# A change to a kernel

A Trainium2 kernel in Tile. Each change is traced through the code before it is run; then its result is given, and at the end why.

## The inputs

From the reference program:

~~~python
D_MODEL = 1024
BATCH = 1
SEQ = 512
DEPTH = 1
DEC_BATCH = 8
DEC_SEQ = 4
PAST_LEN = 2048
PAGE_SIZE = 128
D_MIX = D_MODEL
D_ATTN = D_MIX // 2
D_GMLP = D_MIX - D_ATTN
HEAD_DIM = 64
N_HEADS = D_ATTN // HEAD_DIM
N_KV = 2
GQA = N_HEADS // N_KV
WINDOW = 128
ROPE_THETA = 10000.0
CHUNK = 128
G_DIM = 64
G_HEADS = D_GMLP // G_DIM
D_FF = 2816
EPS = 1e-6
Q_W = N_HEADS * HEAD_DIM
KV_W = N_KV * HEAD_DIM
D_IN = Q_W + 2 * KV_W + 2 * D_GMLP
kernel_name = "hymba_swa_sink_gmlp_macaron_step"
_first_inputs = setup_inputs
_narrow_inputs = setup_inputs
~~~

The reference program's inputs, by name, type and shape:

~~~text
x_prompt: float32 [1, 512, 1024]
x_sample: float32 [8, 4, 1024]
cache_k_win: float32 [1, 8, 128, 2, 64]
cache_v_win: float32 [1, 8, 128, 2, 64]
norm_ffn1: float32 [1, 1024]
ffn1_gate: float32 [1, 1024, 2816]
ffn1_up: float32 [1, 1024, 2816]
ffn1_down: float32 [1, 2816, 1024]
norm_mix: float32 [1, 1024]
w_in: float32 [1, 1024, 1792]
attn_sinks: float32 [1, 8]
gmlp_v_norm: float32 [1, 512]
gmlp_w_s: float32 [1, 8, 128, 128]
gmlp_b_s: float32 [1, 8, 128]
norm_attn_out: float32 [1, 512]
norm_gmlp_out: float32 [1, 512]
w_out: float32 [1, 1024, 1024]
norm_ffn2: float32 [1, 1024]
ffn2_gate: float32 [1, 1024, 2816]
ffn2_up: float32 [1, 1024, 2816]
ffn2_down: float32 [1, 2816, 1024]
norm_final: float32 [1024]
~~~

## The kernel

This version passes the check below.

~~~python
import numpy as np
import concourse.bass as bass
import concourse.tile as tile
from concourse import mybir
F32 = mybir.dt.float32
F32R = mybir.dt.float32r
AF = mybir.ActivationFunctionType
ALU = mybir.AluOpType
PSUM = bass.MemoryType.PSUM
D = 1024
ND = 8
DFF = 2816
NF = 22
NP = 512
NSMP = 32
NT = NP + NSMP
HT = NT // 2
EPS = 1e-6
CHUNKS = [(0, 6), (6, 6), (12, 6), (18, 4)]
P_MM = 113.4
RAW_BUFS = 5
W_BUFS = 5
class Prog:
    def __init__(self, tc, a):
        self.tc = tc
        self.nc = tc.nc
        self.a = a
        self.side = []
        self.credit = 0.0
        self.n3 = 0
        self.deferred = []
    def tick(self, ns):
        self.credit += ns
        while self.side and self.credit >= self.side[0][1]:
            self.credit = 0.0
            self._advance()
    def _advance(self):
        g = self.side[0][0]
        try:
            self.side[0][1] = next(g)
        except StopIteration:
            self.side.pop(0)
    def drain(self):
        while self.side:
            self._advance()
        self.credit = 0.0
    def add_side(self, gen, first=0.0):
        if not self.side:
            self.credit = 0.0
        self.side.append([gen, first])
    def defer(self, holder, fn):
        self.deferred.append(fn)
        self.flush(holder, 2)
    def flush(self, holder, keep=0):
        while self.deferred and ("R" in holder or len(self.deferred) > keep):
            if "R" not in holder:
                self.drain()
            self.deferred.pop(0)()
    def stream(self, units):
        self.units = units
        self.pieces = []
        for ui, (ap, nk) in enumerate(units):
            for c in range(2):
                self.pieces.append((ui, c, nk))
        self.raw = {}
        self.w = {}
        self.next_load = 0
        self.next_hi = 0
        self.next_lo = 0
    def load_one(self, parts=1):
        i = self.next_load
        if i >= len(self.pieces):
            return
        self.next_load += 1
        ui, c, nk = self.pieces[i]
        t = self.p_raw.tile([128, 1024], F32, tag="raw", name=f"raw{i}")
        w = nk * 128 // parts
        for j in range(parts):
            self.nc.sync.dma_start(out=t[:, j * w:(j + 1) * w], in_=self.units[ui][0][:, c, j * w:(j + 1) * w])
        self.raw[i] = t
    def conv_hi(self, parts=1):
        i = self.next_hi
        if i >= len(self.pieces):
            return
        self.next_hi += 1
        w = self.pieces[i][2] * 128 // parts
        h = self.p_w.tile([128, 1024], F32R, tag="wh", name=f"wh{i}")
        for j in range(parts):
            self.nc.scalar.activation(h[:, j * w:(j + 1) * w], self.raw[i][:, j * w:(j + 1) * w], AF.Copy)
        self.w[i] = [h, None]
    def conv_lo(self, parts=1):
        i = self.next_lo
        if i >= len(self.pieces):
            return
        self.next_lo += 1
        w = self.pieces[i][2] * 128 // parts
        l = self.p_w.tile([128, 1024], F32R, tag="wl", name=f"wl{i}")
        for j in range(parts):
            s = slice(j * w, (j + 1) * w)
            self.nc.vector.tensor_tensor(l[:, s], self.raw[i][:, s], self.w[i][0][:, s], op=ALU.subtract)
        self.w[i][1] = l
        del self.raw[i]
        self.load_one()
    def conv_step(self):
        self.conv_lo()
        self.conv_hi()
    def gemm_T(self, acc, piece, off, rhs_h, rhs_l, order, gs=(0, 1)):
        mm = self.nc.tensor.matmul
        wh, wl = self.w[piece]
        n = len(order)
        for i, k in enumerate(order):
            ws = slice((off + k) * 128, (off + k) * 128 + 128)
            first, last = i == 0, i == n - 1
            h, l = rhs_h(k), rhs_l(k)
            for g in gs:
                mm(acc[:, g, :HT], wh[:, ws], h[:, g * HT:(g + 1) * HT], start=first, stop=False)
            for g in gs:
                mm(acc[:, g, :HT], wh[:, ws], l[:, g * HT:(g + 1) * HT], start=False, stop=False)
            for g in gs:
                mm(acc[:, g, :HT], wl[:, ws], h[:, g * HT:(g + 1) * HT], start=False, stop=last)
            self.tick(3 * len(gs) * P_MM)
    def acc(self, name, three=False):
        if three:
            self.n3 += 1
            if self.n3 % 3 == 0:
                return self.p_sp.tile([128, 2, 512], F32, tag="sp", name=name)
        return self.p_acc.tile([128, 2, 512], F32, tag="acc", name=name)
    @staticmethod
    def g2(ap):
        return ap.rearrange("p (g n) -> p g n", g=2)
    def rstat(self, ss, n, tag, holder):
        nc = self.nc
        pss = self.p_ms.tile([128, 8], F32, tag="tr", name=f"pss_{tag}")
        for s in range(5):
            t0 = min(s * 128, NT - 128)
            nc.tensor.matmul(pss[:, s:s + 1], ss[:, t0:t0 + 128], self.ones[:, 0:1], start=True, stop=True)
        nc.tensor.matmul(pss[0:32, 5:6], ss[:, NP:NT], self.ones[:, 0:1], start=True, stop=True)
        var = self.p_st.tile([128, 6], F32, tag="var", name=f"var_{tag}")
        rs = self.p_st.tile([128, 6], F32, tag="rs", name=f"rs_{tag}")
        nc.gpsimd.memset(var[:, 5:6], 1.0)
        nc.vector.tensor_scalar(var[:, 0:5], pss[:, 0:5], 1.0 / n, EPS, op0=ALU.mult, op1=ALU.add)
        nc.vector.tensor_scalar(var[0:32, 5:6], pss[0:32, 5:6], 1.0 / n, EPS, op0=ALU.mult, op1=ALU.add)
        nc.gpsimd.tensor_tensor(rs, var, self.mhalf, op=ALU.pow)
        dg = self.p_st.tile([128, 5, 128], F32, tag="sq", name=f"dg_{tag}")
        nc.vector.tensor_tensor(dg, self.ident[:, None, :].to_broadcast([128, 5, 128]),
                                rs[:, 0:5][:, :, None].to_broadcast([128, 5, 128]), op=ALU.mult)
        holder["rs"] = rs
        yield 3600.0
        b0 = self.p_ms.tile([128, 512], F32, tag="tr", name=f"rb0_{tag}")
        b1 = self.p_ms.tile([128, 512], F32, tag="po", name=f"rb1_{tag}")
        nc.tensor.matmul(b0, self.ones, dg[:, 0:4, :], start=True, stop=True)
        nc.tensor.matmul(b1[:, 0:128], self.ones, dg[:, 4, :], start=True, stop=True)
        R = self.p_st.tile([128, NT], F32, tag="R", name=f"R_{tag}")
        nc.scalar.copy(R[:, 0:NP], b0)
        nc.vector.tensor_copy(R[:, NP:NT], b1[:, 96:128])
        holder["R"] = R
    def sq_acc(self, x_ap, ss, first, tag):
        nc = self.nc
        if first:
            nc.scalar.activation(ss, x_ap, AF.Square)
            return
        n = x_ap.shape[-1]
        sq = self.p_st.tile([128, 5, 128], F32, tag="sq", name=f"sq_{tag}")
        sq = sq.rearrange("p a b -> p (a b)")[:, 0:n]
        nc.scalar.activation(sq, x_ap, AF.Square)
        nc.vector.tensor_tensor(ss, ss, sq, op=ALU.add)
    def split_gain(self, x_ap, gcol, hi, lo):
        nc = self.nc
        nc.vector.tensor_scalar(hi, x_ap, gcol, None, op0=ALU.mult)
        nc.vector.scalar_tensor_tensor(out=lo, in0=x_ap, scalar=gcol, in1=hi, op0=ALU.mult, op1=ALU.subtract)
    def down(self, tag, ci, f0, nf, pc, H, post, final):
        nc = self.nc
        last = ci == len(CHUNKS) - 1
        def add_half(ad, m, gs):
            lo, hi = gs[0] * HT, gs[-1] * HT + HT
            xm = self.x[:, m, lo:hi]
            v = (lambda t: self.g2(t)) if len(gs) == 2 else (lambda t: t)
            src = ad[:, :, :HT] if len(gs) == 2 else ad[:, gs[0], :HT]
            nc.vector.scalar_tensor_tensor(out=v(xm), in0=src, scalar=0.5, in1=v(xm), op0=ALU.mult, op1=ALU.add)
        groups = [(0,), (1,)] if last and final else [(0, 1)]
        for gs in groups:
            for m in range(ND):
                p, off = (pc + m, 0) if nf > 4 else (pc + m // 2, (m % 2) * nf)
                ad = self.acc(f"ad{tag}_{ci}_{m}_{gs[0]}", True)
                self.gemm_T(ad, p, off, lambda k: H[f0 + k][0], lambda k: H[f0 + k][1], range(nf), gs)
                add_half(ad, m, gs)
                if last:
                    if final:
                        final(m, gs[0])
                    else:
                        post(m)
                if nf > 4 or m % 2:
                    self.conv_step()
    def ffn(self, tag, piece0, holder, post, final=None):
        nc = self.nc
        tc = self.tc
        st = {}
        with tc.tile_pool(name=f"h_{tag}", bufs=1) as p_h, tc.tile_pool(name=f"f_{tag}", bufs=2) as p_f:
            H = {}
            pc = piece0
            for ci, (f0, nf) in enumerate(CHUNKS):
                for f in range(f0, f0 + nf):
                    ag = self.acc(f"ag{tag}_{f}", True)
                    self.gemm_T(ag, pc, 0, self.rh, self.rl, range(ND))
                    self.conv_step()
                    s = p_f.tile([128, NT], F32, tag="s", name=f"s{tag}_{f}")
                    def ev_gate(ag=ag, s=s):
                        nc.vector.tensor_tensor(self.g2(s), ag[:, :, :HT], self.g2(holder["R"]), op=ALU.mult)
                        nc.scalar.activation(s, s, AF.Silu)
                    self.defer(holder, ev_gate)
                    pc += 1
                    au = self.acc(f"au{tag}_{f}", True)
                    self.gemm_T(au, pc, 0, self.rh, self.rl, range(ND))
                    self.conv_step()
                    pc += 1
                    H[f] = (p_h.tile([128, NT], F32R, tag="hh", bufs=8, name=f"hh{tag}_{f}"),
                            p_h.tile([128, NT], F32R, tag="hl", bufs=8, name=f"hl{tag}_{f}"))
                    hp = p_f.tile([128, NT], F32, tag="hp", name=f"hp{tag}_{f}")
                    def ev_up(au=au, s=s, hp=hp, h=H[f]):
                        nc.vector.tensor_tensor(s, s, holder["R"], op=ALU.mult)
                        nc.vector.tensor_tensor(self.g2(hp), au[:, :, :HT], self.g2(s), op=ALU.mult)
                        nc.scalar.activation(h[0], hp, AF.Copy)
                        nc.vector.tensor_tensor(h[1], hp, h[0], op=ALU.subtract)
                    self.defer(holder, ev_up)
                self.flush(holder)
                self.down(tag, ci, f0, nf, pc, H, post, final)
                pc += ND if nf > 4 else ND // 2
        return pc
    def rh(self, k):
        return self.xh[:, self.xo[k], :]
    def rl(self, k):
        return self.xl[:, self.xo[k], :]
    def post_norm(self, gains, ss, tag):
        def f(m):
            self.split_gain(self.x[:, m, :], gains[:, m:m + 1], self.rh(m), self.rl(m))
            self.sq_acc(self.x[:, m, :], ss, m == 0, f"{tag}{m}")
        return f
    def mix(self, pc, hold):
        nc = self.nc
        tc = self.tc
        a = self.a
        mm = nc.tensor.matmul
        g2 = self.g2
        from contextlib import ExitStack
        scratch = ExitStack()
        with tc.tile_pool(name="mx", bufs=1) as pm, tc.tile_pool(name="mxr", bufs=2) as pr, scratch:
            pb = scratch.enter_context(tc.tile_pool(name="mxb", bufs=2))
            def big(name):
                return pb.tile([128, 2304], F32, tag="big", name=name)
            rC, rS, maskp, masks, sinkb = self.pre
            kcv = big("kcv")[:, 0:2048].rearrange("p (i b s) -> p i b s", i=2, b=8)
            nc.gpsimd.dma_start(out=kcv, in_=a["kcv"])
            kct, vc = kcv[:, 0], kcv[:, 1]
            qT = pm.tile([128, 4, NT], F32, name="qT")
            yT = qT
            qs = pm.tile([128, 8, 4, 4], F32, name="qs")
            kT = pm.tile([128, NT], F32, name="kT")
            vt = pm.tile([128, 4, 128], F32, name="vt")
            vs = pm.tile([32, 128], F32, name="vs")
            gv = pm.tile([128, 5, 512], F32, name="gv")
            u = pm.tile([128, 4, NT], F32, name="u")
            ssa = self.p_st.tile([128, NT], F32, tag="ss", bufs=1, name="ssa")
            def t544(name):
                return pr.tile([128, NT], F32, tag="t", bufs=5, name=name)
            S = {}
            def exps(so, mx, sink, nh, w, key):
                st = pr.tile([128, 5, 8], F32, tag="smst", bufs=2, name=f"st{key}")
                nm, es, sm, mm_, rd = (st[:, i, :nh] for i in range(5))
                nc.vector.tensor_tensor(mm_, mx, sink, op=ALU.max)
                nc.vector.tensor_scalar(nm, mm_, -1.0, None, op0=ALU.mult)
                nc.vector.tensor_tensor(es, sink, mm_, op=ALU.subtract)
                nc.scalar.activation(es, es, AF.Exp)
                for h in range(nh):
                    nc.scalar.activation(so[:, h, :w], so[:, h, :w], AF.Exp, bias=nm[:, h:h + 1],
                                         accum_out=sm[:, h:h + 1])
                return st
            def norms(so, st, nh, w):
                es, sm, rd = st[:, 1, :nh], st[:, 2, :nh], st[:, 4, :nh]
                nc.vector.tensor_tensor(sm, sm, es, op=ALU.add)
                nc.vector.reciprocal(rd, sm)
                for h in range(nh):
                    nc.vector.tensor_scalar(so[:, h, :w], so[:, h, :w], rd[:, h:h + 1], None, op0=ALU.mult)
            def scores(n, jp):
                q0 = n * 128
                k0 = max(0, q0 - 128)
                w = q0 + 128 - k0
                if jp == 0:
                    S[n] = (big(f"so{n}")[:, 0:2048].rearrange("p (h s) -> p h s", h=8),
                            pr.tile([128, 8], F32, tag="mx", name=f"mx{n}"), w)
                so, mx, w = S[n]
                sp = self.p_sp.tile([128, 2, 512], F32, tag="sp", name=f"sp{n}_{jp}")
                for g in range(2):
                    gs = slice(g * 64, g * 64 + 64)
                    for jj in range(2):
                        j = jp * 2 + jj
                        mm(sp[:, g, jj * 256:jj * 256 + w], qT[gs, j, q0:q0 + 128], kT[gs, k0:k0 + w],
                           start=True, stop=True)
                for g in range(2):
                    for jj in range(2):
                        h = g * 4 + jp * 2 + jj
                        nc.vector.tensor_tensor_reduce(so[:, h, :w], sp[:, g, jj * 256:jj * 256 + w],
                                                       maskp[:, 256 - w:256], scale=0.125, scalar=-3.0e38,
                                                       op0=ALU.add, op1=ALU.max, accum_out=mx[:, h:h + 1])
            def probs(n):
                so, mx, w = S[n]
                S["st", n] = exps(so, mx, sinkb, 8, w, n)
            def pnorm(n):
                so, mx, w = S[n]
                norms(so, S["st", n], 8, w)
            def transp(n, kb, g):
                so, mx, w = S[n]
                tp = self.p_ms.tile([128, 512], F32, tag=("tr", "po")[g], name=f"tp{n}_{kb}_{g}")
                for j in range(4):
                    nc.tensor.transpose(tp[:, j * 128:(j + 1) * 128],
                                        so[:, g * 4 + j, kb * 128:(kb + 1) * 128], self.ident)
                t = t544(f"PT{n}_{kb}_{g}")[:, 0:512]
                nc.scalar.copy(t, tp)
                S["PT", n, kb, g] = t
            def pv(n):
                nkb = S[n][2] // 128
                po = self.p_ms.tile([128, 512], F32, tag="tr", name=f"po{n}")
                for kb in range(nkb):
                    for g in range(2):
                        mm(po[g * 64:(g + 1) * 64, :], vt[:, n - nkb + 1 + kb, g * 64:(g + 1) * 64],
                           S["PT", n, kb, g], start=(kb == 0), stop=(kb == nkb - 1))
                nc.vector.tensor_copy(yT[:, :, n * 128:(n + 1) * 128], po.rearrange("p (j q) -> p j q", j=4))
            def sample_scores1():
                qsv = qs.rearrange("p b j t -> p (b j t)")
                sp = self.p_sp.tile([128, 2, 512], F32, tag="sp", name="sps")
                for b in range(8):
                    for g in range(2):
                        gs = slice(g * 64, g * 64 + 64)
                        mm(sp[:, g, b * 16:(b + 1) * 16], kct[gs, b, :], qsv[gs, b * 16:(b + 1) * 16],
                           start=True, stop=True)
                sT = t544("sT")[:, 0:256].rearrange("p (g k) -> p g k", g=2)
                nc.scalar.copy(sT, sp[:, :, 0:128])
                S["sT"] = sT
            def sample_scores2():
                qsv = qs.rearrange("p b j t -> p (b j t)")
                sT = S["sT"]
                sr = self.p_sp.tile([128, 2, 512], F32, tag="sp", name="srow")
                for g in range(2):
                    gs = slice(g * 64, g * 64 + 64)
                    nc.tensor.transpose(sr[:, g, 0:128], sT[:, g, :], self.ident)
                    mm(sr[:, g, 128:160], qsv[gs, :], kT[gs, NP:NT], start=True, stop=True)
                so = t544("sos")[:, 0:320].rearrange("p (g k) -> p g k", g=2)
                mx = pr.tile([128, 8], F32, tag="mx", name="mxs")
                for g in range(2):
                    nc.vector.tensor_tensor_reduce(so[:, g, :], sr[:, g, 0:160], masks, scale=0.125,
                                                   scalar=-3.0e38, op0=ALU.add, op1=ALU.max,
                                                   accum_out=mx[:, g:g + 1])
                S["s"] = (so, exps(so, mx[:, 0:2], self.cols[:, 40:42], 2, 160, "s"))
            def sample_T():
                so, st = S["s"]
                norms(so, st, 2, 160)
                tp = self.p_ms.tile([128, 512], F32, tag="tr", name="tps")
                for g in range(2):
                    nc.tensor.transpose(tp[:, g * 128:(g + 1) * 128], so[:, g, 0:128], self.ident)
                    nc.tensor.transpose(tp[0:32, 256 + g * 128:256 + (g + 1) * 128], so[:, g, 128:160], self.ident)
                t = t544("PTs")
                nc.vector.tensor_copy(t[:, 0:256], tp[:, 0:256])
                nc.vector.tensor_copy(t[0:32, 256:512], tp[0:32, 256:512])
                S["sPT"] = t
            def sample_pv():
                t = S["sPT"]
                po = self.p_ms.tile([128, 512], F32, tag="po", name="pos")
                for g in range(2):
                    gs = slice(g * 64, g * 64 + 64)
                    mm(po[gs, 0:128], vs[:, gs], t[0:32, 256 + g * 128:384 + g * 128], start=True, stop=False)
                    for b in range(8):
                        mm(po[gs, b * 16:(b + 1) * 16], vc[:, b, gs], t[:, g * 128 + b * 16:g * 128 + (b + 1) * 16],
                           start=False, stop=(b == 7))
                nc.vector.tensor_copy(yT[:, :, NP:NT].rearrange("p j (b t) -> p j b t", b=8),
                                      po[:, 0:128].rearrange("p (b j t) -> p j b t", b=8, j=4))
            def k_out():
                tp = self.p_ms.tile([128, 512], F32, tag="po", name="tpk")
                nc.tensor.transpose(tp[:, 0:128], kT[:, 384:512], self.ident)
                nc.tensor.transpose(tp[0:32, 128:256], kT[:, NP:NT], self.ident)
                ko = t544("ko")[:, 0:256].rearrange("p (g k) -> p g k", g=2)
                nc.vector.tensor_copy(ko[:, 0, :], tp[:, 0:128])
                nc.vector.tensor_copy(ko[0:32, 1, :], tp[0:32, 128:256])
                nc.gpsimd.dma_start(out=a["kwp"], in_=ko[:, 0, :])
                for b in range(8):
                    nc.gpsimd.dma_start(out=a["kws"][b, 124:128, :], in_=ko[b * 4:(b + 1) * 4, 1, :])
            def v_out(part):
                if part == 0:
                    tp = self.p_ms.tile([128, 512], F32, tag="tr", name="tpv")
                    for s in range(4):
                        nc.tensor.transpose(tp[:, s * 128:(s + 1) * 128], vT[:, s * 128:(s + 1) * 128], self.ident)
                    nc.vector.tensor_copy(vt, tp.rearrange("p (s d) -> p s d", s=4))
                    return
                tp = self.p_ms.tile([128, 512], F32, tag="po", name="tpvs")
                nc.tensor.transpose(tp[0:32, 0:128], vT[:, NP:NT], self.ident)
                nc.vector.tensor_copy(vs, tp[0:32, 0:128])
                nc.gpsimd.dma_start(out=a["vwp"], in_=vt[:, 3, :])
                for b in range(8):
                    nc.gpsimd.dma_start(out=a["vws"][b, 124:128, :], in_=vs[b * 4:(b + 1) * 4, :])
            def y_sq(src, ss, tag):
                for i in range(4):
                    self.sq_acc(src[:, i, :], ss, i == 0, f"{tag}{i}")
                yield 0.0
            def y_split():
                for i in range(4):
                    self.split_gain(yT[:, i, :], self.cols[:, 32 + i:33 + i], self.xh[:, 8 + i, :],
                                    self.xl[:, 8 + i, :])
            def y_apply(o, src, gcol, hd):
                R = hd["R"]
                def lo(i):
                    nc.vector.tensor_tensor(self.xl[:, o + i, :], src[:, i, :], self.xh[:, o + i, :],
                                            op=ALU.subtract)
                for i in range(4):
                    nc.vector.scalar_tensor_tensor(out=src[:, i, :], in0=src[:, i, :], scalar=gcol[:, i:i + 1],
                                                   in1=R, op0=ALU.mult, op1=ALU.mult)
                    nc.scalar.activation(self.xh[:, o + i, :], src[:, i, :], AF.Copy)
                    if i:
                        lo(i - 1)
                lo(3)
            def gv_act():
                nc.gpsimd.memset(ssv, 1.0)
                for s in range(5):
                    tn = 128 if s < 4 else 32
                    nc.scalar.activation(gv[:tn, s, :], gv[:tn, s, :], AF.Gelu_apprx_tanh)
                for s in range(5):
                    tn = 128 if s < 4 else 32
                    sqv = t544(f"sqv{s}")
                    nc.scalar.activation(sqv[:tn, 0:512], gv[:tn, s, :], AF.Square, accum_out=ssv[:tn, s:s + 1])
            def gv_norm(wts):
                nc.vector.tensor_scalar(ssv, ssv, 1.0 / 512, EPS, op0=ALU.mult, op1=ALU.add)
                nc.gpsimd.tensor_tensor(rv, ssv, self.mhalf, op=ALU.pow)
                for s in range(5):
                    tn = 128 if s < 4 else 32
                    nc.vector.scalar_tensor_tensor(out=gv[:tn, s, :], in0=gv[:tn, s, :], scalar=rv[:tn, s:s + 1],
                                                   in1=wts["gvg"][:tn, :], op0=ALU.mult, op1=ALU.mult)
                nc.gpsimd.dma_start(out=a["gvp"], in_=gv[:, 3, :])
                nc.gpsimd.dma_start(out=a["gvs"], in_=gv[:32, 4, :])
            def spatial_weights():
                t = big("sgw")
                w = {"gvg": t[:, 0:512], "wst": t[:, 512:1536].rearrange("p (h t) -> p h t", h=8),
                     "bst": t[:, 1536:2048].rearrange("p (i t) -> p i t", i=4),
                     "wss": t[0:32, 2048:2304].rearrange("p (h t) -> p h t", h=8)}
                nc.gpsimd.dma_start(out=w["gvg"], in_=a["gvg"].to_broadcast([128, 512]))
                nc.gpsimd.dma_start(out=w["wst"], in_=a["wst"])
                nc.gpsimd.dma_start(out=w["wss"], in_=a["wss"])
                for e in range(2):
                    nc.gpsimd.dma_start(out=w["bst"][e * 64:(e + 1) * 64],
                                        in_=a["bs"][e:e + 1].to_broadcast([64, 4, 128]))
                for n, q in (("wst", 128), ("wss", 32)):
                    nc.gpsimd.affine_select(out=w[n], in_=w[n], pattern=[[0, 8], [1, q]], base=0,
                                            channel_multiplier=-1, compare_op=ALU.is_ge, fill=0.0)
                return w
            def spatial(w, mt):
                for i in range(4):
                    mp = self.p_ms.tile([128, 512], F32, tag="tr", name=f"mp{i}")
                    msp = self.p_ms.tile([128, 512], F32, tag="po", name=f"msp{i}")
                    for c in range(4):
                        for e in range(2):
                            h = 2 * i + e
                            mm(mp[e * 64:(e + 1) * 64, c * 128:(c + 1) * 128], gv[:, c, h * 64:(h + 1) * 64],
                               w["wst"][:, h, :], start=True, stop=True)
                    for e in range(2):
                        h = 2 * i + e
                        mm(msp[e * 64:(e + 1) * 64, 0:32], gv[0:32, 4, h * 64:(h + 1) * 64], w["wss"][:, h, :],
                           start=True, stop=True)
                    nc.vector.tensor_tensor(mt[:, i, 0:NP].rearrange("p (c t) -> p c t", c=4),
                                            mp.rearrange("p (c t) -> p c t", c=4),
                                            w["bst"][:, i:i + 1, :].to_broadcast([128, 4, 128]), op=ALU.add)
                    nc.vector.tensor_tensor(mt[:, i, NP:NT].rearrange("p (b t) -> p b t", b=8),
                                            msp[:, 0:32].rearrange("p (b t) -> p b t", b=8),
                                            w["bst"][:, i:i + 1, 0:4].to_broadcast([128, 8, 4]), op=ALU.add)
                    yield 1000.0
            def u_gelu(j):
                nc.scalar.activation(u[:, j, :], u[:, j, :], AF.Gelu_apprx_tanh)
            def mixing():
                sample_scores1()
                yield 600.0
                v_out(0)
                yield 200.0
                k_out()
                yield 500.0
                scores(0, 0)
                yield 500.0
                v_out(1)
                yield 800.0
                sample_scores2()
                yield 800.0
                scores(0, 1)
                yield 1500.0
                sample_T()
                probs(0)
                yield 1500.0
                sample_pv()
                yield 300.0
                scores(1, 0)
                yield 1300.0
                scores(1, 1)
                pnorm(0)
                yield 2000.0
                for n in range(4):
                    for kb in range(S[n][2] // 128):
                        for g in range(2):
                            transp(n, kb, g)
                            yield 500.0
                    if n < 3:
                        probs(n + 1)
                    else:
                        gv_act()
                        S["gelu"] = 1
                        for j in range(4):
                            if ("u", j) in S:
                                u_gelu(j)
                    yield 500.0
                    pv(n)
                    if n < 2:
                        yield 300.0
                        scores(n + 2, 0)
                        yield 1300.0
                        scores(n + 2, 1)
                        yield 1500.0
                    else:
                        yield 3000.0
                    if n < 3:
                        pnorm(n + 1)
                    if n == 2:
                        w = spatial_weights()
                    yield 1500.0
                gv_norm(w)
                yield from y_sq(yT, ssa, "a")
                y_split()
                yield 5000.0
                mt = big("mt")[:, 0:2176].rearrange("p (i t) -> p i t", i=4)
                yield from spatial(w, mt)
                yield from self.rstat(ssa, 512, "a", hold_a)
                S["mt"] = mt
                yield 0.0
            def gmlp_tail():
                mt = S["mt"]
                for i in range(4):
                    nc.vector.tensor_tensor(u[:, i, :], u[:, i, :], mt[:, i, :], op=ALU.mult)
                ssg = self.p_st.tile([128, NT], F32, tag="ss", bufs=1, name="ssg")
                yield from y_sq(u, ssg, "g")
                yield 4500.0
                yield from self.rstat(ssg, 512, "g", hold_g)
                y_apply(4, u, self.cols[:, 36:40], hold_g)
            ssv = pm.tile([128, 6], F32, name="ssv")
            rv = pm.tile([128, 6], F32, name="rv")
            hold_a = {}
            hold_g = {}
            CR, SR = rC, rS
            vT = t544("vT")
            kq = [("k", 0), ("q", 0), ("q", 1), ("q", 2), ("q", 3), ("v", 0)]
            def ev_z(i, kind, j, ac):
                R = hold["R"]
                if i == 0:
                    nc.vector.tensor_tensor(CR, rC, R, op=ALU.mult)
                    nc.vector.tensor_tensor(SR, rS, R, op=ALU.mult)
                if kind == "v":
                    nc.vector.tensor_tensor(g2(vT), ac[:, :, :HT], g2(R), op=ALU.mult)
                    return
                rot = t544(f"rot{i}")
                for b in range(4):
                    nc.scalar.copy(g2(rot[b * 32:(b + 1) * 32, :]), ac[(b ^ 1) * 32:(b ^ 1) * 32 + 32, :, :HT])
                zc = t544(f"zc{i}")
                nc.vector.tensor_tensor(g2(zc), ac[:, :, :HT], g2(CR), op=ALU.mult)
                nc.vector.tensor_tensor(rot, rot, SR, op=ALU.mult)
                if kind == "k":
                    nc.vector.tensor_tensor(kT, zc, rot, op=ALU.add)
                else:
                    nc.vector.tensor_tensor(qT[:, j, 0:NP], zc[:, 0:NP], rot[:, 0:NP], op=ALU.add)
                    nc.vector.tensor_tensor(qs[:, :, j, :],
                                            zc[:, NP:NT].rearrange("p (b t) -> p b t", b=8),
                                            rot[:, NP:NT].rearrange("p (b t) -> p b t", b=8), op=ALU.add)
            for i, (kind, j) in enumerate(kq):
                ac = self.acc(f"z{kind}{j}", True)
                self.gemm_T(ac, pc, 0, self.rh, self.rl, range(ND))
                pc += 1
                self.conv_step()
                self.defer(hold, lambda i=i, kind=kind, j=j, ac=ac: ev_z(i, kind, j, ac))
            self.flush(hold)
            R = hold["R"]
            rs = hold["rs"]
            def tok_gemm(out, s, p):
                t0, tn = s * 128, (128 if s < 4 else 32)
                for k in range(ND):
                    wh, wl = self.w[p + k // 4]
                    ws = slice((k % 4) * 256, (k % 4) * 256 + 256)
                    oo = out[:tn, 0, 0:256]
                    xh, xl = self.xh[:, k, t0:t0 + tn], self.xl[:, k, t0:t0 + tn]
                    mm(oo, xh, wh[:, ws], start=(k == 0), stop=False)
                    mm(oo, xh, wl[:, ws], start=False, stop=False)
                    mm(oo, xl, wh[:, ws], start=False, stop=(k == ND - 1))
                    self.tick(3 * 107.0)
            self.add_side(mixing(), 2000.0)
            for gh in range(2):
                for s in range(5):
                    ac = self.acc(f"zg{gh}{s}")
                    tok_gemm(ac, s, pc)
                    tn, col = (128, rs[:, s:s + 1]) if s < 4 else (32, rs[0:32, 5:6])
                    nc.vector.tensor_scalar(gv[:tn, s, gh * 256:(gh + 1) * 256], ac[:tn, 0, 0:256], col, None,
                                            op0=ALU.mult)
                self.conv_step()
                self.conv_step()
                pc += 2
            S["gv"] = 1
            for j in range(4):
                ac = self.acc(f"zu{j}")
                self.gemm_T(ac, pc, 0, self.rh, self.rl, range(ND))
                pc += 1
                nc.vector.tensor_tensor(g2(u[:, j, :]), ac[:, :, :HT], g2(R), op=ALU.mult)
                S["u", j] = 1
                if "gelu" in S:
                    u_gelu(j)
                self.conv_step()
            self.drain()
            self.add_side(gmlp_tail())
            self.xo = [0, 1, 2, 3, 8, 9, 10, 11]
            for half in range(2):
                yo = 8 if half == 0 else 4
                for m in range(ND):
                    if half == 1 and m == 0:
                        self.drain()
                        ss2 = self.p_st.tile([128, NT], F32, tag="ss", bufs=1, name="ss2")
                        post = self.post_norm(self.cols[:, 16:24], ss2, "n3")
                    ac = self.acc(f"o{half}{m}", True)
                    self.gemm_T(ac, pc + m // 2, (m % 2) * 4, lambda k: self.xh[:, yo + k, :],
                                lambda k: self.xl[:, yo + k, :], range(4))
                    xm = self.x[:, m, :]
                    if half == 0:
                        t = t544(f"oa{m}")
                        nc.vector.tensor_tensor(g2(t), ac[:, :, :HT], g2(hold_a["R"]), op=ALU.mult)
                        nc.vector.tensor_tensor(xm, xm, t, op=ALU.add)
                    else:
                        nc.vector.tensor_tensor(g2(xm), ac[:, :, :HT], g2(xm), op=ALU.add)
                    if half == 1:
                        post(m)
                    if m % 2:
                        self.conv_step()
                pc += 4
        return pc, ss2
    def run(self):
        nc = self.nc
        tc = self.tc
        a = self.a
        P = 128
        units = []
        for l in (1, 2):
            for ci, (f0, nf) in enumerate(CHUNKS):
                for f in range(f0, f0 + nf):
                    units.append((a[f"wgu{l}"][f], 8))
                for mp in range(4 if nf > 4 else 2):
                    units.append((a[f"wd{l}_{ci}"][mp], nf if nf > 4 else 2 * nf))
            if l == 1:
                for i in range(7):
                    units.append((a["win"][i], 8))
                for i in range(4):
                    units.append((a["wout"][i], 8))
        self.stream(units)
        from contextlib import ExitStack
        with ExitStack() as ctx:
            pool = lambda name, bufs, **k: ctx.enter_context(tc.tile_pool(name=name, bufs=bufs, **k))
            self.p_c = pool("const", 1)
            self.p_raw = pool("raw", RAW_BUFS)
            self.p_w = pool("w", W_BUFS)
            self.p_st = pool("st", 2)
            self.p_acc = pool("acc", 2, space=PSUM)
            self.p_sp = pool("sp", 1, space=PSUM)
            self.p_ms = pool("ms", 1, space=PSUM)
            ctx.enter_context(tc.manual_schedule())
            self.x = self.p_c.tile([128, ND, NT], F32, name="x")
            self.xh = self.p_c.tile([128, 12, NT], F32R, name="xh")
            self.xl = self.p_c.tile([128, 12, NT], F32R, name="xl")
            self.xo = list(range(ND))
            self.cols = self.p_c.tile([128, 48], F32, name="cols")
            self.ident = self.p_c.tile([128, 128], F32, name="ident")
            nc.scalar.dma_start(out=self.cols, in_=a["cols"])
            self.load_one(2)
            for k in range(ND):
                nc.sync.dma_start(out=self.x[:, k, :], in_=a["x"][:, k, :])
                if k == 3:
                    self.load_one()
            for _ in range(RAW_BUFS - 2):
                self.load_one()
            nc.gpsimd.dma_start(out=self.ident, in_=a["ident"])
            self.ones = self.p_c.tile([128, 128], F32, name="ones")
            nc.vector.memset(self.ones, 1.0)
            self.mhalf = self.p_c.tile([128, 6], F32, name="mhalf")
            nc.vector.memset(self.mhalf, -0.5)
            p_pre = pool("pre", 1)
            self.pre = []
            for n, w in (("rope_c", NT), ("rope_s", NT), ("mask_p", 256), ("mask_s", 160), ("sinks", 8)):
                t = p_pre.tile([128, w], F32, name=f"pre_{n}")
                src = a["sinks"].to_broadcast([128, 8]) if n == "sinks" else a[n]
                nc.gpsimd.dma_start(out=t, in_=src)
                self.pre.append(t)
            nc.gpsimd.dma_start(out=a["kws"][:, 0:124, :], in_=a["kc"][:, 4:128, :])
            nc.gpsimd.dma_start(out=a["vws"][:, 0:124, :], in_=a["vcr"][:, 4:128, :])
            ss = self.p_st.tile([128, NT], F32, tag="ss", bufs=1, name="ss0")
            self.conv_hi(2)
            for k in range(ND):
                g = self.cols[:, k:k + 1]
                nc.scalar.activation(self.rh(k), self.x[:, k, :], AF.Copy, scale=g)
                if k == 0:
                    self.conv_lo(2)
                nc.vector.scalar_tensor_tensor(out=self.rl(k), in0=self.x[:, k, :], scalar=g, in1=self.rh(k),
                                               op0=ALU.mult, op1=ALU.subtract)
                if k == 4:
                    self.conv_hi()
            self.conv_lo()
            for k in range(ND):
                self.sq_acc(self.x[:, k, :], ss, k == 0, f"n1{k}")
                if k == 4:
                    self.conv_hi()
            self.conv_step()
            self.conv_step()
            h1 = {}
            self.add_side(self.rstat(ss, D, "n1", h1), 9500.0)
            ss1 = self.p_st.tile([128, NT], F32, tag="ss", bufs=1, name="ss1")
            pc = self.ffn("a", 0, h1, self.post_norm(self.cols[:, 8:16], ss1, "n2"))
            h2 = {}
            self.add_side(self.rstat(ss1, D, "n2", h2), 4500.0)
            pc, ss2 = self.mix(pc, h2)
            h3 = {}
            self.add_side(self.rstat(ss2, D, "n3", h3), 4500.0)
            ss3 = self.p_st.tile([128, NT], F32, tag="ss", bufs=1, name="ss3")
            def fin(m, g):
                self.sq_acc(self.x[:, m, g * HT:(g + 1) * HT], ss3[:, g * HT:(g + 1) * HT], m == 0, f"fin{m}{g}")
                if m == ND - 1:
                    gen = self.final_norm(ss3, g)
                    if g == 0:
                        self.add_side(gen, 1500.0)
                    else:
                        self.drain()
                        for _ in gen:
                            pass
            self.ffn("b", pc, h3, None, fin)
    def final_norm(self, ss, g):
        nc = self.nc
        t0 = g * HT
        offs = [0, 128, HT - 128]
        pss = self.p_ms.tile([128, 512], F32, tag="tr", name=f"pssf{g}")
        for s, o in enumerate(offs):
            nc.tensor.matmul(pss[:, s:s + 1], ss[:, t0 + o:t0 + o + 128], self.ones[:, 0:1], start=True, stop=True)
        var = self.p_st.tile([128, 6], F32, tag="var", name=f"varf{g}")
        rs = self.p_st.tile([128, 6], F32, tag="rs", name=f"rsf{g}")
        nc.vector.tensor_scalar(var[:, 0:3], pss[:, 0:3], 1.0 / D, EPS, op0=ALU.mult, op1=ALU.add)
        nc.gpsimd.tensor_tensor(rs[:, 0:3], var[:, 0:3], self.mhalf[:, 0:3], op=ALU.pow)
        dg = self.p_st.tile([128, 5, 128], F32, tag="sq", name=f"dgf{g}")
        nc.vector.tensor_tensor(dg[:, 0:3, :], self.ident[:, None, :].to_broadcast([128, 3, 128]),
                                rs[:, 0:3][:, :, None].to_broadcast([128, 3, 128]), op=ALU.mult)
        yield 3000.0
        pR = self.p_ms.tile([128, 512], F32, tag="po", name=f"pRf{g}")
        for s, o in enumerate(offs):
            nc.tensor.matmul(pR[:, o:o + 128], self.ones, dg[:, s, :], start=True, stop=True)
        yield 0.0
        for m in range(ND):
            xm = self.x[:, m, t0:t0 + HT]
            nc.vector.scalar_tensor_tensor(out=xm, in0=xm, scalar=self.cols[:, 24 + m:25 + m], in1=pR[:, 0:HT],
                                           op0=ALU.mult, op1=ALU.mult)
            nc.sync.dma_start(out=self.a["y"][:, m, t0:t0 + HT], in_=xm)
            if m % 2:
                yield 600.0
def _tables():
    inv = np.float32(10000.0) ** (-np.arange(0, 64, 2, dtype=np.float32) / np.float32(64))
    pos = np.concatenate([np.arange(NP), 2048 + np.tile(np.arange(4), 8)]).astype(np.float32)
    ang = inv[:, None] * pos[None, :]
    c, s = np.cos(ang).astype(np.float32), np.sin(ang).astype(np.float32)
    rope = np.stack([np.tile(c, (4, 1)), np.concatenate([-s, s, -s, s])])
    qi, sj = np.arange(128)[:, None], np.arange(256)[None, :]
    dist = 128 + qi - sj
    mask_p = np.where((dist >= 0) & (dist < 128), 0.0, -1e30).astype(np.float32)
    r = np.arange(128)
    rb, rt = r // 16, r % 4
    c1 = np.where(np.arange(128)[None, :] >= rt[:, None] + 1, 0.0, -1e30)
    nb, nt = np.arange(32) // 4, np.arange(32) % 4
    c2 = np.where((nb[None, :] == rb[:, None]) & (nt[None, :] <= rt[:, None]), 0.0, -1e30)
    mask_s = np.concatenate([c1, c2], axis=1).astype(np.float32)
    return rope.astype(np.float32), mask_p, mask_s
def _arrange(i):
    C = np.ascontiguousarray
    f = {n: np.asarray(v) for n, v in i.items()}
    d = {}
    xt = np.concatenate([f["x_prompt"][0], f["x_sample"].reshape(NSMP, D)]).T
    d["x"] = C(xt.reshape(ND, 128, NT).transpose(1, 0, 2))
    for l in (1, 2):
        g = f[f"ffn{l}_gate"][0].reshape(ND, 128, NF, 128)
        u = f[f"ffn{l}_up"][0].reshape(ND, 128, NF, 128)
        gu = np.stack([g, u])
        d[f"wgu{l}"] = C(gu.transpose(3, 2, 0, 1, 4).reshape(NF, 128, 2, ND * 128))
        dn = f[f"ffn{l}_down"][0].reshape(NF, 128, 4, 2, 128)
        for ci, (f0, nf) in enumerate(CHUNKS):
            t = dn[f0:f0 + nf]
            if nf > 4:
                d[f"wd{l}_{ci}"] = C(t.transpose(2, 1, 3, 0, 4).reshape(4, 128, 2, nf * 128))
            else:
                t = t.reshape(nf, 128, 2, 2, 2, 128)
                d[f"wd{l}_{ci}"] = C(t.transpose(2, 1, 3, 4, 0, 5).reshape(2, 128, 2, 2 * nf * 128))
    w = f["w_in"][0]
    q, k, v, u, gv = np.split(w, [512, 640, 768, 1280], axis=1)
    q = q.reshape(D, 2, 4, 64).transpose(0, 2, 1, 3).reshape(D, 512)
    lay = lambda t, n: t.reshape(ND, 128, n, 2, 128).transpose(2, 1, 3, 0, 4).reshape(n, 128, 2, ND * 128)
    gl = gv.reshape(2, 4, 128, 2, 256).transpose(3, 2, 0, 1, 4).reshape(2, 128, 2, 1024)
    d["win"] = C(np.concatenate([lay(np.concatenate([k, q, v], axis=1), 3), gl, lay(u, 2)]))
    wo = f["w_out"][0]
    wa = wo[:512].reshape(2, 4, 64, D).transpose(1, 0, 2, 3).reshape(512, D)
    wo = np.stack([wa, wo[512:]]).reshape(2, 4, 128, 2, 2, 2, 128)
    d["wout"] = C(wo.transpose(0, 3, 2, 4, 5, 1, 6).reshape(4, 128, 2, 1024))
    col = lambda n: f[n].reshape(-1, 128).T
    ga = f["norm_attn_out"].reshape(2, 4, 64).transpose(1, 0, 2).reshape(4, 128).T
    sk = f["attn_sinks"][0]
    sc = np.broadcast_to(sk.reshape(2, 1, 4, 1), (2, 8, 4, 4)).reshape(2, 128).T
    d["cols"] = C(np.concatenate([col("norm_ffn1"), col("norm_mix"), col("norm_ffn2"), col("norm_final"),
                                  ga, col("norm_gmlp_out"), sc, np.zeros((128, 6), np.float32)], axis=1))
    d["sinks"] = C(sk.reshape(1, 8))
    kc, vc = f["cache_k_win"][0], f["cache_v_win"][0]
    d["kcv"] = C(np.stack([kc.transpose(2, 3, 0, 1).reshape(128, 8, 128),
                           vc.transpose(1, 0, 2, 3).reshape(128, 8, 128)], axis=1))
    d["kc"] = C(kc.reshape(8, 128, 128))
    d["vcr"] = C(vc.reshape(8, 128, 128))
    d["gvg"] = C(f["gmlp_v_norm"].reshape(1, 512))
    ws = f["gmlp_w_s"][0]
    d["wst"] = C(ws.transpose(2, 0, 1))
    wss = np.zeros((8, 4, 8, 8, 4), np.float32)
    for b in range(8):
        wss[b, :, :, b, :] = ws[:, :4, :4].transpose(2, 0, 1)
    d["wss"] = wss.reshape(32, 8, 32)
    d["bs"] = C(f["gmlp_b_s"][0].reshape(4, 2, 128).transpose(1, 0, 2))
    rope, d["mask_p"], d["mask_s"] = _tables()
    d["rope_c"], d["rope_s"] = C(rope[0]), C(rope[1])
    d["ident"] = np.eye(128, dtype=np.float32)
    return d
_OUTS = {"y": (128, ND, NT), "kwp": (128, 128), "vwp": (128, 128), "kws": (8, 128, 128), "vws": (8, 128, 128),
         "gvp": (128, 512), "gvs": (32, 512)}
def build(arrays):
    import concourse.bacc as bacc
    nc = bacc.Bacc("TRN2", target_bir_lowering=False, num_devices=1)
    a = {}
    for n, v in arrays.items():
        a[n] = nc.dram_tensor(n, v.shape, F32, kind="ExternalInput").ap()
    for n, s in _OUTS.items():
        a[n] = nc.dram_tensor(n, s, F32, kind="ExternalOutput").ap()
    with tile.TileContext(nc) as tc:
        Prog(tc, a).run()
    return nc
def kernel(**inputs):
    from concourse.bass_utils import run_bass_kernel_spmd
    arrays = _arrange(inputs)
    nc = build(arrays)
    o = run_bass_kernel_spmd(nc, [arrays], core_ids=[0]).results[0]
    y = o["y"].transpose(1, 0, 2).reshape(D, NT).T
    return (np.ascontiguousarray(y[:NP]).reshape(1, NP, D),
            np.ascontiguousarray(y[NP:]).reshape(8, 4, D),
            o["kwp"].reshape(1, 1, 128, 2, 64),
            o["vwp"].reshape(1, 1, 128, 2, 64),
            o["kws"].reshape(1, 8, 128, 2, 64),
            o["vws"].reshape(1, 8, 128, 2, 64),
            o["gvp"].reshape(1, 1, 128, 8, 64),
            o["gvs"].reshape(1, 8, 4, 8, 64))
~~~

## The check

Each version is built for the chip and then run in the instruction-level simulator with its race detector on. The run must end, and the outputs must be finite and agree with the reference within bounds. A version can fail by a data race, a semaphore race, a deadlock, NaN or inf, wrong values, a read of memory that it has not written, or a refusal by the build. The simulator fills memory that was never written with NaN and refuses most reads of bytes that still belong to an earlier tile. Tile gives a tile its slot at its first write; tiles of one tag take their slots in the order in which the code first writes them, while other ready work may be reordered; a deadlock over slots is found when the kernel is built.

## Change 1, to the kernel above

~~~diff
--- before.py
+++ after.py
@@ -398,7 +398,6 @@
             def y_sq(src, ss, tag):
                 for i in range(4):
                     self.sq_acc(src[:, i, :], ss, i == 0, f"{tag}{i}")
-                yield 0.0
             def y_split():
                 for i in range(4):
                     self.split_gain(yT[:, i, :], self.cols[:, 32 + i:33 + i], self.xh[:, 8 + i, :],
@@ -448,7 +447,7 @@
                     nc.gpsimd.affine_select(out=w[n], in_=w[n], pattern=[[0, 8], [1, q]], base=0,
                                             channel_multiplier=-1, compare_op=ALU.is_ge, fill=0.0)
                 return w
-            def spatial(w, mt):
+            def spatial(w, mt, ssg):
                 for i in range(4):
                     mp = self.p_ms.tile([128, 512], F32, tag="tr", name=f"mp{i}")
                     msp = self.p_ms.tile([128, 512], F32, tag="po", name=f"msp{i}")
@@ -467,6 +466,8 @@
                     nc.vector.tensor_tensor(mt[:, i, NP:NT].rearrange("p (b t) -> p b t", b=8),
                                             msp[:, 0:32].rearrange("p (b t) -> p b t", b=8),
                                             w["bst"][:, i:i + 1, 0:4].to_broadcast([128, 8, 4]), op=ALU.add)
+                    nc.vector.tensor_tensor(u[:, i, :], u[:, i, :], mt[:, i, :], op=ALU.mult)
+                    self.sq_acc(u[:, i, :], ssg, i == 0, f"g{i}")
                     yield 1000.0
             def u_gelu(j):
                 nc.scalar.activation(u[:, j, :], u[:, j, :], AF.Gelu_apprx_tanh)
@@ -523,22 +524,18 @@
                     if n == 2:
                         w = spatial_weights()
                     yield 1500.0
+                y_split()
+                S["split"] = 1
+                y_sq(yT, ssa, "a")
                 gv_norm(w)
-                yield from y_sq(yT, ssa, "a")
-                y_split()
-                yield 5000.0
+                while "u" not in S:
+                    yield 300.0
+                yield 1500.0
+                yield from self.rstat(ssa, 512, "a", hold_a)
                 mt = big("mt")[:, 0:2176].rearrange("p (i t) -> p i t", i=4)
-                yield from spatial(w, mt)
-                yield from self.rstat(ssa, 512, "a", hold_a)
-                S["mt"] = mt
-                yield 0.0
-            def gmlp_tail():
-                mt = S["mt"]
-                for i in range(4):
-                    nc.vector.tensor_tensor(u[:, i, :], u[:, i, :], mt[:, i, :], op=ALU.mult)
                 ssg = self.p_st.tile([128, NT], F32, tag="ss", bufs=1, name="ssg")
-                yield from y_sq(u, ssg, "g")
-                yield 4500.0
+                yield from spatial(w, mt, ssg)
+                yield 2000.0
                 yield from self.rstat(ssg, 512, "g", hold_g)
                 y_apply(4, u, self.cols[:, 36:40], hold_g)
             ssv = pm.tile([128, 6], F32, name="ssv")
@@ -610,8 +607,9 @@
                 if "gelu" in S:
                     u_gelu(j)
                 self.conv_step()
-            self.drain()
-            self.add_side(gmlp_tail())
+            S["u"] = 1
+            while "split" not in S:
+                self._advance()
             self.xo = [0, 1, 2, 3, 8, 9, 10, 11]
             for half in range(2):
                 yo = 8 if half == 0 else 4
@@ -623,17 +621,20 @@
                     ac = self.acc(f"o{half}{m}", True)
                     self.gemm_T(ac, pc + m // 2, (m % 2) * 4, lambda k: self.xh[:, yo + k, :],
                                 lambda k: self.xl[:, yo + k, :], range(4))
-                    xm = self.x[:, m, :]
-                    if half == 0:
+                    if m % 2:
+                        self.conv_step()
+                    def ev_a(m=m, ac=ac):
+                        xm = self.x[:, m, :]
                         t = t544(f"oa{m}")
                         nc.vector.tensor_tensor(g2(t), ac[:, :, :HT], g2(hold_a["R"]), op=ALU.mult)
                         nc.vector.tensor_tensor(xm, xm, t, op=ALU.add)
+                    if half == 0:
+                        self.defer(hold_a, ev_a)
                     else:
+                        xm = self.x[:, m, :]
                         nc.vector.tensor_tensor(g2(xm), ac[:, :, :HT], g2(xm), op=ALU.add)
-                    if half == 1:
                         post(m)
-                    if m % 2:
-                        self.conv_step()
+                self.flush(hold_a)
                 pc += 4
         return pc, ss2
     def run(self):
~~~

### Trace

1. The hunks, in order.
- `y_sq` loses its `yield` and becomes a plain function; touches `yT`, `ssa`, tag "sq".
- `spatial` takes `ssg`.
- `spatial` gains the `u *= mt` multiply and `sq_acc(u, ssg)` per i; touches `u`, `mt`, tags "sq" and "ss".
- The tail of `mixing` becomes `y_split`, `y_sq`, `gv_norm`, a loop until `"u" in S`, `rstat(ssa)`, `spatial`, `rstat(ssg)`, `y_apply`; `gmlp_tail` goes. Touches tags "tr", "po", "big", "ss", "R", "rs", "var".
- `self.drain()` before the output projection is replaced by advancing until `"split" in S`.
- Half 0 evacuation becomes `ev_a`, deferred on `hold_a`; `conv_step` moves ahead of the evacuation; `flush(hold_a)` closes each half. Touches tags "acc" (2 slots), "sp" (1 slot), "t", "wh", "wl".

2. `y_sq` is now called without `yield from` and has no `yield`, so its four `sq_acc` calls are traced at once. `gmlp_tail` was its only other caller. The key `"u"` is a string, distinct from the tuples `("u", j)`, so the wait loop ends only after `S["u"] = 1`.

3. How far does `mixing` get under the ticks before `S["u"] = 1`? A `tok_gemm` tick is 321, with 10 × 8 = 80 ticks. A `gemm_T` tick is 3·2·113.4 = 680.4, with 32 ticks for u. Credit resets to 0 at each advance.
- At 321, the thresholds 2000, 600, 200, 500, 500, 800, 800, 1500, 1500, 300, 1300, 2000 cost 7, 2, 1, 2, 2, 3, 3, 5, 5, 1, 5, 7 = 43 ticks.
- n=0 (w=128, one kb): 500, 500, 500, 300, 1300, 1500, 1500 cost 2+2+2+1+5+5+5 = 22, total 65.
- n=1 (two kb): five 500s cost 10 (75), 300 costs 1 (76); four ticks give 1284 < 1300 at tick 80.
- At 680.4: 1300 clears on tick 1, then 1500 and 1500 cost 3 each (7). n=2: five 500s (12), 3000 costs 5 (17), 1500 costs 3 (20). n=3: four 500s; the advance at tick 24 runs `gv_act` and sets "gelu". Then 25 runs `pv(3)`, 3000 reaches 30, and 1500 needs three ticks but only two remain.

The `while "split" not in S` loop therefore does one advance: `y_split`, `y_sq`, `gv_norm`. `"u"` is already present, so the generator stops at `yield 1500.0`.

4. Gelu coverage: tick 24 is the last tick inside `gemm_T` for j=2, before `S["u", 2]` is set. The side applies `u_gelu` to j=0 and 1, and the main loop applies it to j=2 and 3. Each u block gets it once, ahead of `spatial`.

5. Are `xh[:, 8:12]` written before half 0 reads them? `y_split` precedes `S["split"] = 1`, and `pv(0..3)` and `sample_pv` precede `y_split`. The read is covered.

6. Which PSUM tag does each `o0m` take? `n3` counts calls with `three=True`: ffn a has 44 + 4·8 = 76, the z blocks 6, total 82. So o00 = 83 (acc), o01 = 84 (sp), o02 = 85 (acc), o03 = 86 (acc), o04 = 87 (sp), o05 = 88, o06 = 89 (acc), o07 = 90 (sp).

7. Does deferral hold a slot that a later matmul needs? A tick here is 680.4, four per m. Leftover credit is 1360.8, because `_advance` called directly does not reset it.
- m=0, tick 1: 2041 ≥ 1500, so the first part of `rstat` a is traced and yields 3600. Three more ticks give 2041. `defer` holds ev_a(0); there is no "R" and the length is 1.
- m=1: 2721.6, 3402, 4082.4; the third tick runs the second part and sets `hold_a["R"]`, then continues into `spatial` i=0. At `defer`, `"R" in holder` flushes ev_a(0) and ev_a(1).
- m≥2: each `ev_a` is traced immediately. o02 takes the acc slot that zu3 left; o03 reuses the slot of o00, whose read is already traced; o04 reuses the sp slot of o01, likewise.

Even with a later "R", `flush(holder, 2)` drains at three pending, which is the three slots available. No slot cycle arises.

8. Tag "ss" has one slot. `ssa` is last read by the `pss` matmuls in the first part of `rstat` a (m=0). `ssg` is first written by `activation(ss, x_ap, AF.Square)` in `spatial` i=0 (m=1), which is later in trace order. `ss2` is created after `self.drain()` at half 1, m=0, when `rstat(ssg)` has been fully traced. The chain ss1, ssa, ssg, ss2 releases in order.

9. Tag "R" has two slots. R_n2 is last read at the u j=3 evacuation. R_a takes the slot of R_n1, and R_g needs the slot of R_n2, which is free. R_a stays live through ev_a(7) alongside R_g: two live tiles, two slots. Timing: `spatial` i=1 at m=2 tick 1, i=2 at tick 3, i=3 at m=3 tick 1, the 2000 yield at tick 3, `rstat` g part one at m=4 tick 2, and part two with `y_apply` six ticks later at m=5 tick 4. "rs" and "var" follow the same rotation; `rs` of n2 is last read in the gv loop.

10. `y_apply(4, ...)` writes `xh`/`xl[:, 4:8]` during half 0. Their last earlier readers are the u gemms; half 0 reads only 8..11. Half 1 reads 4..7 after the drain. `post(m)` writes `xo` slots 0..3 and 8..11, as before.

11. Tag "big" has two slots, allocated in the order kcv, so0, so1, so2, so3, sgw, mt. `mt` needs the slot of so3, last read by `transp(3, ...)`, which is traced earlier. `mt[:, i, 0:NP]` and `mt[:, i, NP:NT]` are both written just above the new multiply, so all 544 columns are defined.

12. Tags "tr" and "po": `b0` and `b1` are copied into R before `mp0` and `msp0` are written in the same advance. Tag "sq": `dg_a` is read by the `b0`/`b1` matmuls before sq_g1 and sq_g2 appear, and `dg_g` follows sq_g3. The added instructions are a VectorE multiply on SBUF tiles starting at partition 0 and the existing `sq_acc` pattern, both legal. `ev_a` has one PSUM input.

13. `conv_step` moved: it still follows the `gemm_T` of odd m, the last reader of piece `pc + m // 2`, so the weight slot it reuses has all its reads traced. Only its place on the VectorE and ScalarE queues relative to the evacuation shifts, and it does not wait on that evacuation.

14. `flush(hold_a)` after each half finds an empty list. x[:, m] gets its half 0 addition before the half 1 addition, and the arithmetic is the same as before. No tile or pool is added.

15. No fault was found. The riskiest new accesses are the deferred read of o00 and o01 and the first write of `ssg` into the single "ss" slot. The first is closed by `"R" in holder` flushing at m=1, before o03 is written; the second by `rstat(ssa, ...)` preceding `spatial`. The version is expected to pass.

Verdict before the run: it passes the check (chance of passing: 88 in 100).

### Result

The version passed the check.

## Why change 1 passed

A near version read memory that it had not written, or went out of bounds:

~~~text
RuntimeError: Attempt to read data for sbuf tensor xh_79 (id: 7) accessed memory that's uninitialized
~~~

From that version to this one:

~~~diff
--- before.py
+++ after.py
@@ -526,4 +526,5 @@
                     yield 1500.0
                 y_split()
+                S["split"] = 1
                 y_sq(yT, ssa, "a")
                 gv_norm(w)
@@ -608,4 +609,6 @@
                 self.conv_step()
             S["u"] = 1
+            while "split" not in S:
+                self._advance()
             self.xo = [0, 1, 2, 3, 8, 9, 10, 11]
             for half in range(2):
~~~

The easiest break is the removed `self.drain()` ahead of the output projection. Half 0 runs `gemm_T` on `self.xh[:, yo + k, :]` with `yo = 8`, and the only writer of `xh[:, 8:12]` and `xl[:, 8:12]` up to that point is `y_split`, inside the side generator `mixing`. The ticks do not carry `mixing` that far. After the 80 gv ticks and 32 u ticks it rests at the `yield 1500.0` for n=3 with credit 1360.8, one advance short of `y_split`. The lines `S["split"] = 1` and `while "split" not in S: self._advance()` force that advance, so the writes are traced before the first half 0 matmul.

The near version lacks both. In `gemm_T` the `self.tick` call follows the matmuls of each k, so the matmuls of o00 for k=0 are traced reading `xh[:, 8, :]` before any write to it. The message names `xh_79` as read while uninitialized; slot 8 is the likely place, since it gives no offset. The rule comes from the code and the message: Tile orders a read only after writes traced before it, so the writer must be traced first. On a chip that read would likely take stale SBUF bytes (not run).

The trace in hindsight. Steps 3 and 5 decided it. The tick count is right (43, 65, 76, then 24, 25, 30), leaving `mixing` one advance short of `y_split`, and step 5 found that `y_split` precedes `S["split"] = 1`. The near version's run confirms this is the access the new loop protects.

Step 15 ranked the deferred reads of o00 and o01 and the first write of `ssg` as the riskiest accesses; the near version shows that the read of `xh[:, 8:12]` was the one with no margin. The pass settles the slot questions on "acc", "sp", "ss", "R" and "big".

To carry over. When a full drain of an interleaved side generator is removed or loosened, list each tile the main path reads next, find its writer in the generator, and confirm that an explicit flag or loop, not the tick count, forces that writer to be traced first.
